# A change to a kernel

A Trainium2 kernel in Tile. Each change is traced through the code before it is run; then its result is given, and at the end why.

## The inputs

From the reference program:

~~~python
D_MODEL = 2048
BATCH = 1
SEQ = 256
DEPTH = 1
MOBA_HEADS = 8
MOBA_HEAD_DIM = 128
MOBA_WIDTH = MOBA_HEADS * MOBA_HEAD_DIM
MOBA_BLOCK = 256
MOBA_TOPK = 3
MOBA_Q_CHUNK = 64
PARTIAL_ROPE_DIM = MOBA_HEAD_DIM // 4
MLA_HEADS = 8
MLA_NOPE_DIM = 128
MLA_ROPE_DIM = 64
MLA_V_DIM = 128
MLA_Q_RANK = 512
MLA_KV_RANK = 256
MLA_WIDTH = MLA_HEADS * MLA_V_DIM
MLA_Q_BLOCK = 128
ROPE_THETA = 500000.0
D_FF = -(-8 * D_MODEL // (3 * 256)) * 256
EPS = 1e-6
N_BRANCHES = 2
IN_SIZES = (MOBA_WIDTH, MOBA_WIDTH, MOBA_WIDTH, MLA_Q_RANK, MLA_KV_RANK, MLA_ROPE_DIM, N_BRANCHES * D_MODEL)
IN_COLS = sum(IN_SIZES)
kernel_name = "hybrid_moba_mla_gated_block"
_drawn_inputs = setup_inputs
def setup_inputs(seed: int = 0) -> dict:
    key = jax.random.key(seed)
    ks = jax.random.split(key, 17)
    def dense(k, shape, fan_in):
        return jax.random.normal(k, shape, jnp.float32) * (fan_in ** -0.5)
    def gain(k, shape):
        return 1.0 + 0.02 * jax.random.normal(k, shape, jnp.float32)
    L = DEPTH
    return {
        "x": jax.random.normal(ks[0], (BATCH, SEQ, D_MODEL), jnp.float32),
        "positions": jnp.broadcast_to(jnp.arange(SEQ, dtype=jnp.int32), (BATCH, SEQ)),
        "attn_norm": gain(ks[1], (L, D_MODEL)),
        "w_in": dense(ks[2], (L, D_MODEL, IN_COLS), D_MODEL),
        "q_norm": gain(ks[3], (L, MLA_Q_RANK)),
        "w_uq": dense(ks[4], (L, MLA_Q_RANK, MLA_HEADS * (MLA_NOPE_DIM + MLA_ROPE_DIM)), MLA_Q_RANK),
        "kv_norm": gain(ks[5], (L, MLA_KV_RANK)),
        "w_ukv": dense(ks[6], (L, MLA_KV_RANK, MLA_HEADS * (MLA_NOPE_DIM + MLA_V_DIM)), MLA_KV_RANK),
        "w_branch_a": dense(ks[7], (L, MOBA_WIDTH, D_MODEL), MOBA_WIDTH),
        "w_branch_b": dense(ks[8], (L, MLA_WIDTH, D_MODEL), MLA_WIDTH),
        "w_out": dense(ks[9], (L, D_MODEL, D_MODEL), D_MODEL),
        "ffn_norm": gain(ks[10], (L, D_MODEL)),
        "w_gate": dense(ks[11], (L, D_MODEL, D_FF), D_MODEL),
        "w_up": dense(ks[12], (L, D_MODEL, D_FF), D_MODEL),
        "w_down": dense(ks[13], (L, D_FF, D_MODEL), D_FF),
        "final_norm": gain(ks[14], (D_MODEL,)),
    }
def setup_inputs(seed=0):
    import zlib
    import numpy as np
    out = dict(_drawn_inputs(seed))
    spreads = {}
    factors = {'attn_norm': 8.0, 'q_norm': 8.0, 'kv_norm': 8.0, 'ffn_norm': 3.927, 'final_norm': 2.786}
    for name, (base, spread) in spreads.items():
        noise = np.random.default_rng([zlib.crc32(name.encode()), seed]).standard_normal(out[name].shape)
        drawn = base * np.exp(spread * noise) if base else spread * noise
        out[name] = __import__('jax').numpy.asarray(drawn.astype(out[name].dtype))
    for name, factor in factors.items():
        out[name] = (out[name] * factor).astype(out[name].dtype)
    return out
~~~

## The kernel

This version passes the check below.

~~~python
import math
from contextlib import ExitStack
import numpy as np
import concourse.bass as bass
import concourse.tile as tile
from concourse import mybir
from concourse._compat import with_exitstack
from concourse.masks import make_identity
F32 = mybir.dt.float32
F32R = mybir.dt.float32r
I32 = mybir.dt.int32
AF = mybir.ActivationFunctionType
OP = mybir.AluOpType
P = 128
NT = 2
S = NT * P
D = 2048
DFF = 5632
HEADS = 8
QR, KVR, ROPE = 512, 256, 64
THETA = 500000.0
EPS = 1e-6
BIG = -3.0e38
SC_A = 128 ** -0.5
SC_B = 192 ** -0.5
CQ0 = 3 * 1024
CKV0 = CQ0 + QR
GA0 = CKV0 + KVR + ROPE
GB0 = GA0 + D
RAWS = 4
AHEAD = 3
START = 8
TAIL = 6
TSLOTS = 33
def _inv2pi_parts():
    from fractions import Fraction
    digits = "0.15915494309189533576888376337251436203445964574045644874766734405889679763422653509"
    r = Fraction(digits)
    parts = []
    for _ in range(5):
        e = math.floor(math.log2(float(abs(r))))
        q = Fraction(2) ** (e - 10)
        c = q * (r // q)
        parts.append(float(c))
        r -= c
    return parts
@with_exitstack
def block_kernel(ctx: ExitStack, tc, x, positions, attn_norm, w_in, q_norm, w_uq, kv_norm, w_ukv,
                 w_branch_a, w_branch_b, w_out, ffn_norm, w_gate, w_up, w_down, final_norm,
                 inv_freq, out):
    nc = tc.nc
    ctx.enter_context(tc.manual_schedule())
    consts = ctx.enter_context(tc.tile_pool(name="consts", bufs=1))
    rawp = ctx.enter_context(tc.tile_pool(name="raw", bufs=RAWS))
    splitp = ctx.enter_context(tc.tile_pool(name="split", bufs=AHEAD + 1))
    tpool = ctx.enter_context(tc.tile_pool(name="big", bufs=TSLOTS))
    work = ctx.enter_context(tc.tile_pool(name="work", bufs=2))
    psum = ctx.enter_context(tc.tile_pool(name="psum", bufs=4, space=bass.MemoryType.PSUM))
    def const(shape, name, dt=F32):
        return consts.tile(shape, dt, name=name)
    def big(shape, name, dt=F32):
        assert int(np.prod(shape[1:])) == 1024
        return tpool.tile(shape, dt, name=name, tag="T")
    def tps(shape, name):
        return psum.tile(shape, F32, name=name, tag="tp")
    f32 = lambda ap: ap.bitcast(F32)
    grow = [big([P, 1024], f"grow{i}")[:, :P] for i in range(2)]
    for g in grow:
        nc.vector.memset(g, 0.0)
    xt = [big([P, NT, 512], f"x{c}") for c in range(4)]
    def load_x(c0, n, eng):
        eng.dma_start(xt[c0 // 512][:, :, c0 % 512:c0 % 512 + n],
                      x[:, c0:c0 + n].rearrange("(t p) n -> p t n", p=P))
    load_x(0, 256, nc.scalar)
    warm = const([P, 1], "warm")
    nc.vector.memset(warm, 1.0)
    nc.scalar.activation(warm, warm, AF.Sqrt)
    ident = const([P, P], "ident")
    make_identity(nc, ident)
    posi = const([P, NT], "posi", I32)
    invf = const([P, 32], "invf")
    gcol = {"attn": 0, "q": 0, "kv": 4, "ffn": 6}
    def load_gain(key, g):
        n = g.shape[0] // P
        nc.sync.dma_start(grow[key != "attn"][gcol[key]:gcol[key] + n, :], g.rearrange("(k p) -> k p", p=P))
    load_gain("attn", attn_norm)
    mask = const([P, 3, P], "mask")
    nc.gpsimd.memset(mask, 0.0)
    for j in (0, 2):
        nc.gpsimd.affine_select(out=mask[:, j, :], in_=mask[:, j, :], pattern=[[-1, P]],
                                compare_op=OP.is_ge, fill=BIG, base=0, channel_multiplier=1)
    maskf = mask.rearrange("p a b -> p (a b)")
    gT = {}
    def gains(i):
        g = gT[i] = const([P, P], f"gT{i}")
        gps = tps([P, P], f"gps{i}")
        nc.tensor.transpose(gps, grow[i], ident)
        nc.vector.tensor_copy(g, gps)
    def gain(key, k):
        return gT[key != "attn"][:, gcol[key] + k: gcol[key] + k + 1]
    def rstd(ss, n, name):
        v, r, t = [const([P, NT], name + x) for x in ("_v", "", "_t")]
        def root():
            nc.vector.tensor_reduce(out=v, in_=ss, axis=mybir.AxisListType.X, op=OP.add)
            nc.vector.tensor_scalar(v, v, 1.0 / n, EPS, op0=OP.mult, op1=OP.add)
            nc.scalar.activation(t, v, AF.Sqrt)
        def invert():
            nc.vector.reciprocal(r, t)
            nc.vector.tensor_mul(t, r, r)
            nc.vector.tensor_mul(t, t, v)
            nc.vector.tensor_scalar(t, t, -0.5, 1.5, op0=OP.mult, op1=OP.add)
            nc.vector.tensor_mul(r, r, t)
        return r, root, invert
    junk = const([P, 512], "junk", mybir.dt.bfloat16)
    def sumsq(src, acc):
        nc.scalar.activation(junk[:, :src.shape[-1]], src, AF.Square, accum_out=acc)
    def split_out(src, hi, lo, scale=None):
        if scale is None:
            nc.scalar.copy(hi, src)
            nc.vector.tensor_sub(lo, src, f32(hi))
        else:
            nc.scalar.mul(hi, src, scale)
            nc.vector.scalar_tensor_tensor(lo, src, scale, f32(hi), op0=OP.mult, op1=OP.subtract)
    def transpose4(nat, hi, lo, name, key=None, k0=0, nk=4, j0=0):
        for j in range(j0, nk, 2):
            tp = tps([P, 2, S], f"{name}_tp{j}")
            for k in range(2):
                for t in range(NT):
                    nc.tensor.transpose(tp[:, k, t * P:(t + 1) * P],
                                        nat[:, t, (j + k) * P:(j + k + 1) * P], ident)
            if key is None:
                split_out(tp, hi[:, j:j + 2, :], lo[:, j:j + 2, :])
            else:
                gk = [gain(key, k0 + j + k) for k in range(2)]
                for k in range(2):
                    nc.scalar.mul(hi[:, j + k, :], tp[:, k, :], gk[k])
                for k in range(2):
                    nc.vector.scalar_tensor_tensor(lo[:, j + k, :], tp[:, k, :], gk[k], f32(hi[:, j + k, :]),
                                                   op0=OP.mult, op1=OP.subtract)
    def spread(d, nat, hi, lo, name, key=None, k0=0):
        for i in range(2):
            later(d + i, lambda i=i: transpose4(nat, hi, lo, name, key, k0, 2 * i + 2, 2 * i))
    def rope(o1, o2, x1, x2, c, s, shape, name):
        ts = [work.tile(shape, F32, name=f"{name}_{i}", tag=f"rope{i}", bufs=1) for i in range(4)]
        nc.vector.tensor_mul(ts[0], x1, c)
        nc.vector.tensor_mul(ts[1], x2, s)
        nc.vector.tensor_mul(ts[2], x2, c)
        nc.vector.tensor_mul(ts[3], x1, s)
        nc.vector.tensor_sub(o1, ts[0], ts[1])
        nc.vector.tensor_add(o2, ts[2], ts[3])
    rt = {}
    def rope_tables():
        v = nc.vector
        sh = [P, NT, 32]
        c = _inv2pi_parts()
        posf = const([P, NT], "posf")
        a, ah, al = const(sh, "ang"), const(sh, "angh", F32R), const(sh, "angl")
        scr = big([P, 1024], "turns")
        scr_i = big([P, 1024], "turns_i", I32)
        f = scr[:, 0:320].rearrange("p (i t f) -> p i t f", i=5, t=NT)
        fl = scr[:, 0:320].rearrange("p (i r) -> p i r", i=5)
        n_f, n_i = scr[:, 320:640], scr_i[:, 0:320]
        acc, tf = scr[:, 640:704], scr[:, 640:768]
        ti, tn = scr_i[:, 320:448], scr[:, 768:896]
        ahf = f32(ah)
        sc = const([P, 2, NT, 32], "sincos")
        sa = const([P, 2, NT, 16], "sincos_a")
        rt["sin"], rt["cos"] = sc[:, 0], sc[:, 1]
        rt["sin_a"], rt["cos_a"] = sa[:, 0], sa[:, 1]
        def angles():
            v.tensor_copy(posf, posi)
            for t in range(NT):
                v.tensor_scalar(a[:, t, :], invf, posf[:, t:t + 1], None, op0=OP.mult)
            v.tensor_copy(ah, a)
            v.tensor_sub(al, a, ahf)
        def products():
            for i, (src, j) in enumerate([(ahf, 0), (ahf, 1), (ahf, 2), (al, 0), (al, 1)]):
                v.tensor_scalar(f[:, i], src, c[j], None, op0=OP.mult)
            v.tensor_copy(n_i, scr[:, 0:320])
            v.tensor_copy(n_f, n_i)
            v.tensor_sub(scr[:, 0:320], scr[:, 0:320], n_f)
        def sums():
            v.tensor_add(acc, fl[:, 2], fl[:, 4])
            for src, j in ((ahf, 3), (ahf, 4), (al, 2), (al, 3)):
                v.scalar_tensor_tensor(acc, src.rearrange("p t f -> p (t f)"), c[j], acc, op0=OP.mult, op1=OP.add)
            for i in (1, 3, 0):
                v.tensor_add(acc, acc, fl[:, i])
        def wrap():
            v.tensor_scalar(scr[:, 704:768], acc, 0.25, None, op0=OP.add)
            v.tensor_copy(ti, tf)
            v.tensor_copy(tn, ti)
            v.tensor_sub(tf, tf, tn)
        def fold():
            for op, back in ((OP.is_gt, OP.subtract), (OP.is_lt, OP.add)):
                v.tensor_scalar(tn, tf, 0.5 if op == OP.is_gt else -0.5, None, op0=op)
                v.tensor_tensor(tf, tf, tn, op=back)
            v.tensor_scalar(tf, tf, 0.49999997, -0.49999997, op0=OP.min, op1=OP.max)
        def sines():
            nc.scalar.activation(sc.rearrange("p a t f -> p (a t f)"), tf, AF.Sin, scale=2.0 * math.pi)
            for i in range(2):
                v.tensor_copy(sa[:, i], sc[:, i].rearrange("p t (f two) -> p t f two", two=2)[:, :, :, 0])
        return [angles, products, sums, wrap, fold, sines]
    jobs = []
    def job(w, kt, lhs, done, name):
        jobs.append(dict(w=w, kt=kt, n=w.shape[1], lhs=lhs, done=done, name=name))
    later_q = {}
    now = [0]
    def later(d, fn):
        later_q.setdefault(now[0] + d, []).append(fn)
    def lhs_of(tiles_hi, tiles_lo):
        return lambda kt, t: (tiles_hi[kt // 4][:, kt % 4, t * P:(t + 1) * P],
                              tiles_lo[kt // 4][:, kt % 4, t * P:(t + 1) * P])
    ssx = const([P, NT, 4], "ssx")
    xh = [big([P, 4, S], f"xh{c}", F32R) for c in range(4)]
    xl = [big([P, 4, S], f"xl{c}", F32R) for c in range(4)]
    R = {}
    def x_piece(i):
        c, j = divmod(i, 2)
        transpose4(xt[c], xh[c], xl[c], f"xT{c}", "attn", 4 * c, 2 * j + 2, 2 * j)
    def x_squares(c):
        for t in range(NT):
            sumsq(xt[c][:, t, :], ssx[:, t, c:c + 1])
    xlhs = lhs_of(xh, xl)
    win = lambda c0, n: w_in[:, c0:c0 + n]
    def scaled(ps, nat, r, eng="v"):
        for t in range(NT):
            if eng == "v":
                nc.vector.tensor_scalar(nat[:, t], ps[t], r[:, t:t + 1], None, op0=OP.mult)
            else:
                nc.scalar.mul(nat[:, t], ps[t], r[:, t:t + 1])
    L = {}
    R["x"], x_root, x_invert = rstd(ssx, D, "rstd_x")
    ssq, sskv = const([P, NT, 1], "ss_q"), const([P, NT, 1], "ss_kv")
    R["q"], q_root, q_invert = rstd(ssq, QR, "rstd_q")
    R["kv"], kv_root, kv_invert = rstd(sskv, KVR, "rstd_kv")
    def cq_done(ps):
        nat = big([P, NT, 512], "cq")
        L["cqh"], L["cql"] = [big([P, 4, S], n, F32R) for n in ("cqh", "cql")]
        def leave():
            scaled(ps, nat, R["x"])
            for t in range(NT):
                sumsq(nat[:, t, :], ssq[:, t])
        later(3, leave)
        spread(6, nat, L["cqh"], L["cql"], "cqT", "q")
        later(6, q_root)
        later(8, q_invert)
    def ckv_done(ps):
        nat = big([P, NT, 512], "ckv")
        scaled(ps, nat[:, :, :KVR + ROPE], R["x"])
        for t in range(NT):
            sumsq(nat[:, t, :KVR], sskv[:, t])
        ckv = L["ckv"] = big([P, 2, 2, S], "ckvT", F32R)
        krp = const([P, NT, 2, P], "krp")
        nc.gpsimd.memset(krp, 0.0)
        kr = L["kr"] = big([P, 2, 2, S], "krT", F32R)
        a = nat[:, :, KVR:KVR + ROPE]
        def rotate():
            rope(krp[:, :, 0, 0:32], krp[:, :, 0, 32:64], a[:, :, 0:32], a[:, :, 32:64], rt["cos"], rt["sin"],
                 [P, NT, 32], "krope")
            nc.vector.tensor_copy(krp[:, :, 1, 64:128], krp[:, :, 0, 0:64])
        later(1, kv_root)
        later(2, lambda: transpose4(nat, ckv[:, 0], ckv[:, 1], "ckvT", "kv", nk=2))
        later(3, kv_invert)
        later(6, rotate)
        later(8, lambda: transpose4(krp.rearrange("p t v d -> p t (v d)"), kr[:, 0], kr[:, 1], "krT", nk=2))
    gates = {}
    def gate_done(key, c):
        def done(ps):
            nat = gates[key, c] = big([P, NT, 512], f"g{key}{c}")
            scaled(ps, nat, R["x"])
        return done
    def sigmoid(key, c):
        g = gates[key, c]
        nc.scalar.activation(g, g, AF.Sigmoid)
    yT = {}
    PT = [const([P, 2, 512], f"PT{i}", F32R) for i in range(2)]
    for p in PT:
        nc.gpsimd.memset(f32(p[:, :, 0:P]), 0.0)
    def attention(branch, h, passes, v_of, scale, d1=3, d2=2):
        st = {}
        def stage_s():
            ps = tps([P, NT, S], f"s{branch}{h}")
            for t in range(NT):
                mm = passes(t)
                for i, (l, r) in enumerate(mm):
                    nc.tensor.matmul(ps[:, t, :], lhsT=l, rhs=r, start=i == 0, stop=i == len(mm) - 1)
            s = work.tile([P, 384], F32, name=f"sm{branch}{h}", tag="s")
            mx = work.tile([P, NT], F32, name=f"mx{branch}{h}", tag="mx")
            rs = work.tile([P, NT], F32, name=f"rs{branch}{h}", tag="rs")
            sl = (slice(0, P), slice(P, 384))
            for t in range(NT):
                n = P * (t + 1)
                nc.vector.tensor_tensor_reduce(out=s[:, sl[t]], in0=ps[:, t, :n], in1=maskf[:, sl[t]], scale=1.0,
                                               scalar=BIG, op0=OP.add, op1=OP.max, accum_out=mx[:, t:t + 1])
            nc.vector.tensor_scalar(mx, mx, -scale, None, op0=OP.mult)
            for t in range(NT):
                nc.scalar.activation(s[:, sl[t]], s[:, sl[t]], AF.Exp, bias=mx[:, t:t + 1], scale=scale,
                                     accum_out=rs[:, t:t + 1])
            nc.vector.reciprocal(rs, rs)
            for t in range(NT):
                nc.vector.tensor_scalar(s[:, sl[t]], s[:, sl[t]], rs[:, t:t + 1], None, op0=OP.mult)
            st["p"] = s
            later(d1, stage_t)
        def stage_t():
            s = st["p"]
            tp = tps([P, 384], f"pT{branch}{h}")
            for i, j in enumerate((2, 0, 1)):
                nc.tensor.transpose(tp[:, i * P:(i + 1) * P], s[:, j * P:(j + 1) * P], ident)
            pt = st["pt"] = PT[h % 2]
            split_out(tp, pt[:, 0, P:512], pt[:, 1, P:512])
            later(d2, stage_y)
        def stage_y():
            yp = tps([P, S], f"y{branch}{h}")
            pt = st["pt"]
            i = 0
            for kt in range(NT):
                vh, vl = v_of(kt)
                r = slice(256, 512) if kt == 0 else slice(0, 256)
                for l, q in ((vh, 0), (vl, 0), (vh, 1)):
                    nc.tensor.matmul(yp, lhsT=l, rhs=pt[:, q, r], start=i == 0, stop=i == 5)
                    i += 1
            yh, yl = yT[branch]
            split_out(yp, yh[h // 4][:, h % 4, :], yl[h // 4][:, h % 4, :])
        stage_s()
    def three(lh, ll, rh, rl):
        return [(lh, rh), (lh, rl), (ll, rh)]
    def new_y(b):
        yT[b] = ([big([P, 4, S], f"y{b}h{i}", F32R) for i in range(2)],
                 [big([P, 4, S], f"y{b}l{i}", F32R) for i in range(2)])
    def uq_done(c):
        def done(ps):
            nat = big([P, NT, 512], f"qn{c}")
            n4 = nat[:, :, :384]
            scaled(ps, n4, R["q"], "a")
            hv = n4.rearrange("p t (h d) -> p t h d", h=2)
            qrn = work.tile([P, NT, 2, ROPE], F32, name=f"qrn{c}", tag="qrn", bufs=1)
            qn = L["qn", c] = big([P, 2, 2, S], f"qnT{c}", F32R)
            if c % 2 == 0:
                L["qr", c // 2] = big([P, 2, 2, S], f"qrT{c}", F32R)
            qr = L["qr", c // 2][:, c % 2]
            def rotate():
                for t in range(NT):
                    cs = rt["cos"][:, t, None, :].to_broadcast([P, 2, 32])
                    sn = rt["sin"][:, t, None, :].to_broadcast([P, 2, 32])
                    rope(qrn[:, t, :, 0:32], qrn[:, t, :, 32:64], hv[:, t, :, 128:160], hv[:, t, :, 160:192],
                         cs, sn, [P, 2, 32], f"qrope{c}{t}")
            def nope_T():
                tp = tps([P, 2, S], f"qn_tp{c}")
                for j in range(2):
                    for t in range(NT):
                        nc.tensor.transpose(tp[:, j, t * P:(t + 1) * P], nat[:, t, j * 192:j * 192 + P], ident)
                split_out(tp, qn[:, 0], qn[:, 1])
            def rope_T():
                tp = tps([P, S], f"qr_tp{c}")
                for t in range(NT):
                    nc.tensor.transpose(tp[:, t * P:(t + 1) * P], qrn[:, t].rearrange("p h d -> p (h d)"), ident)
                split_out(tp, qr[:, 0], qr[:, 1])
            later(2, nope_T)
            later(4, rotate)
            later(6, rope_T)
        return done
    def ukv_done(c):
        def done(ps):
            kn = work.tile([P, NT, 2, P], F32, name=f"kn{c}", tag="kn", bufs=1)
            vt = L["v", c] = big([P, 2, NT, 2 * P], f"v{c}", F32R)
            r = R["kv"]
            for t in range(NT):
                pv = ps[t].rearrange("p (h d) -> p h d", h=2)
                nc.scalar.mul(kn[:, t], pv[:, :, :P], r[:, t:t + 1])
                vv = vt.rearrange("p l t (h d) -> p l t h d", h=2)
                split_out(pv[:, :, P:], vv[:, 0, t], vv[:, 1, t], r[:, t:t + 1])
            kT = L["kn", c] = big([P, 2, 2, S], f"knT{c}", F32R)
            def go():
                tp = tps([P, 2, S], f"kn_tp{c}")
                for j in range(2):
                    for t in range(NT):
                        nc.tensor.transpose(tp[:, j, t * P:(t + 1) * P], kn[:, t, j, :], ident)
                split_out(tp, kT[:, 0], kT[:, 1])
            later(2, go)
            if c == 0:
                new_y("b")
            for j in range(2):
                later(7 + 3 * j, lambda j=j: mla_head(c, j))
        return done
    def mla_head(c, j):
        qn, kn, qr, kr, v = L["qn", c], L["kn", c], L["qr", c // 2][:, c % 2], L["kr"], L["v", c]
        def passes(t):
            q = slice(t * P, (t + 1) * P)
            return (three(qn[:, 0, j, q], qn[:, 1, j, q], kn[:, 0, j], kn[:, 1, j])
                    + three(qr[:, 0, q], qr[:, 1, q], kr[:, 0, j], kr[:, 1, j]))
        attention("b", 2 * c + j, passes,
                  lambda kt: (v[:, 0, kt, j * P:(j + 1) * P], v[:, 1, kt, j * P:(j + 1) * P]), SC_B)
    def qk_done(key, c):
        def done(ps):
            nat = big([P, NT, 512], f"{key}a{c}")
            scaled(ps, nat, R["x"], "a")
            hv = nat.rearrange("p t (h d) -> p t h d", h=4)
            def rotate(t):
                cs = rt["cos_a"][:, t, None, :].to_broadcast([P, 4, 16])
                sn = rt["sin_a"][:, t, None, :].to_broadcast([P, 4, 16])
                rope(hv[:, t, :, 0:16], hv[:, t, :, 16:32], hv[:, t, :, 0:16], hv[:, t, :, 16:32],
                     cs, sn, [P, 4, 16], f"{key}rope{c}{t}")
            hi, lo = L[key, c] = [big([P, 4, S], f"{key}T{l}{c}", F32R) for l in "hl"]
            for t in range(NT):
                later(4 + t, lambda t=t: rotate(t))
            spread(7, nat, hi, lo, f"{key}T{c}")
        return done
    def v_done(c):
        def done(ps):
            hi, lo = L["va", c] = [big([P, NT, 512], f"va{l}{c}", F32R) for l in "hl"]
            for t in range(NT):
                split_out(ps[t], hi[:, t], lo[:, t], R["x"][:, t:t + 1])
            if c == 0:
                new_y("a")
            for j in range(4):
                later(2 + 4 * j, lambda j=j: moba_head(c, j))
        return done
    def moba_head(c, j):
        (qh, ql), (kh, kl), (vh, vl) = L["q", c], L["k", c], L["va", c]
        def passes(t):
            q = slice(t * P, (t + 1) * P)
            return three(qh[:, j, q], ql[:, j, q], kh[:, j], kl[:, j])
        attention("a", 4 * c + j, passes,
                  lambda kt: (vh[:, kt, j * P:(j + 1) * P], vl[:, kt, j * P:(j + 1) * P]), SC_A)
    def wb_done(c):
        def done(ps):
            g = gates["b", c]
            for t in range(NT):
                nc.vector.tensor_mul(g[:, t], ps[t], g[:, t])
        return done
    mh, ml, hh, hl = [], [], [], []
    ssh = const([P, NT, 4], "ssh")
    ssf = const([P, NT, 4], "ssf")
    R["h"], h_root, h_invert = rstd(ssh, D, "rstd_h")
    def wa_done(c):
        def done(ps):
            a, b = gates["a", c], gates["b", c]
            for t in range(NT):
                nc.vector.tensor_mul(a[:, t], ps[t], a[:, t])
            nc.vector.tensor_add(b, a, b)
            mh.append(big([P, 4, S], f"mh{c}", F32R))
            ml.append(big([P, 4, S], f"ml{c}", F32R))
            spread(2, b, mh[c], ml[c], f"mT{c}")
        return done
    def wout_done(c):
        def done(ps):
            h = xt[c]
            for t in range(NT):
                nc.vector.tensor_add(h[:, t], ps[t], h[:, t])
                sumsq(h[:, t], ssh[:, t, c:c + 1])
            hh.append(big([P, 4, S], f"hh{c}", F32R))
            hl.append(big([P, 4, S], f"hl{c}", F32R))
            spread(2, h, hh[c], hl[c], f"hT{c}", "ffn", 4 * c)
            if c == 3:
                later(3, h_root)
                later(5, h_invert)
        return done
    ah, al_ = [], []
    def gate_ff_done(c):
        def done(ps):
            s = L["sil", c] = big([P, NT, 512], f"sil{c}")
            for t in range(NT):
                nc.scalar.activation(s[:, t], ps[t], AF.Silu, scale=R["h"][:, t:t + 1])
        return done
    def up_done(c):
        def done(ps):
            s = L["sil", c]
            for t in range(NT):
                nc.vector.scalar_tensor_tensor(s[:, t], ps[t], R["h"][:, t:t + 1], s[:, t], op0=OP.mult, op1=OP.mult)
            ah.append(big([P, 4, S], f"ah{c}", F32R))
            al_.append(big([P, 4, S], f"al{c}", F32R))
            spread(2, s, ah[c], al_[c], f"aT{c}")
        return done
    def load_gfin():
        gf = L["gf"] = [big([P, 2, 512], f"gf{i}") for i in range(2)]
        for i in range(2):
            nc.sync.dma_start(gf[i].rearrange("p a b -> p (a b)"),
                              final_norm[i * 1024:(i + 1) * 1024].partition_broadcast(P))
    vf = const([P, NT], "vf")
    o_dram = out.rearrange("(t p) n -> p t n", p=P)
    def down_done(c):
        def done(ps):
            h = xt[c]
            for t in range(NT):
                nc.vector.tensor_add(h[:, t], ps[t], h[:, t])
                sumsq(h[:, t], ssf[:, t, c:c + 1])
                nc.vector.tensor_mul(h[:, t], h[:, t], L["gf"][c // 2][:, c % 2])
        return done
    def begin_norm():
        nc.vector.tensor_reduce(out=vf, in_=ssf[:, :, 0:3], axis=mybir.AxisListType.X, op=OP.add)
        nc.vector.tensor_scalar(vf, vf, EPS * D, None, op0=OP.add)
        nc.scalar.activation(warm, warm, AF.Sqrt)
    def last_done(t, ps):
        h, g = xt[3], L["gf"][1][:, 1]
        v, r, u, ss = [const([P, n], f"{x}_f{t}") for x, n in (("v", 1), ("r", 1), ("u", 1), ("ss", 2))]
        for i in range(2):
            sl = slice(256 * i, 256 * i + 256)
            nc.vector.tensor_add(h[:, t, sl], ps[:, sl], h[:, t, sl])
            sumsq(h[:, t, sl], ss[:, i:i + 1])
        nc.vector.tensor_scalar(v, ss[:, 0:1], ss[:, 1:2], vf[:, t:t + 1], op0=OP.add, op1=OP.add)
        nc.scalar.activation(u, v, AF.Sqrt, scale=1.0 / D)
        nc.vector.reciprocal(r, u)
        nc.vector.scalar_tensor_tensor(u, r, v, r, op0=OP.mult, op1=OP.mult)
        nc.vector.tensor_scalar(u, u, -0.5 / D, 1.5, op0=OP.mult, op1=OP.add)
        nc.vector.tensor_mul(r, r, u)
        for c in (0, 1, 3, 2):
            hc = xt[c][:, t]
            if c == 0:
                nc.vector.tensor_scalar(hc, hc, r, None, op0=OP.mult)
            elif c == 3:
                nc.vector.scalar_tensor_tensor(hc, hc, r, g, op0=OP.mult, op1=OP.mult)
            else:
                nc.scalar.mul(hc, hc, r)
            nc.sync.dma_start(o_dram[:, t, c * 512:(c + 1) * 512], hc)
    job(win(CQ0, QR), 16, xlhs, cq_done, "cq")
    def gate_job(key, c):
        job(win((GA0 if key == "a" else GB0) + 512 * c, 512), 16, xlhs, gate_done(key, c), f"g{key}{c}")
    gate_job("b", 0)
    job(win(CKV0, KVR + ROPE), 16, xlhs, ckv_done, "ckv")
    fill = [lambda: gate_job("b", 2), lambda: gate_job("b", 3),
            lambda: job(win(0, 512), 16, xlhs, qk_done("q", 0), "q0"),
            lambda: job(win(1024, 512), 16, xlhs, qk_done("k", 0), "k0")]
    gate_job("b", 1)
    for c in range(4):
        job(w_uq[:, 384 * c:384 * (c + 1)], 4,
            lambda kt, t: (L["cqh"][:, kt, t * P:(t + 1) * P], L["cql"][:, kt, t * P:(t + 1) * P]),
            uq_done(c), f"uq{c}")
        job(w_ukv[:, 512 * c:512 * (c + 1)], 2,
            lambda kt, t: (L["ckv"][:, 0, kt, t * P:(t + 1) * P], L["ckv"][:, 1, kt, t * P:(t + 1) * P]),
            ukv_done(c), f"ukv{c}")
        fill[c]()
    job(win(2048, 512), 16, xlhs, v_done(0), "v0")
    ylhs = lambda b: (lambda kt, t: lhs_of(*yT[b])(kt, t))
    for c in range(4):
        job(w_branch_b[:, 512 * c:512 * (c + 1)], 8, ylhs("b"), wb_done(c), f"wb{c}")
    job(win(512, 512), 16, xlhs, qk_done("q", 1), "q1")
    job(win(1536, 512), 16, xlhs, qk_done("k", 1), "k1")
    job(win(2560, 512), 16, xlhs, v_done(1), "v1")
    for c in range(4):
        gate_job("a", c)
    for c in range(4):
        job(w_branch_a[:, 512 * c:512 * (c + 1)], 8, ylhs("a"), wa_done(c), f"wa{c}")
    for c in range(4):
        job(w_out[:, 512 * c:512 * (c + 1)], 16, lhs_of(mh, ml), wout_done(c), f"wo{c}")
    for c in range(11):
        job(w_gate[:, 512 * c:512 * (c + 1)], 16, lhs_of(hh, hl), gate_ff_done(c), f"ga{c}")
        job(w_up[:, 512 * c:512 * (c + 1)], 16, lhs_of(hh, hl), up_done(c), f"up{c}")
    for c in range(4):
        job(w_down[:, 512 * c:512 * (c + 1)], 44, lhs_of(ah, al_), down_done(c), f"dn{c}")
    groups, steps = [], []
    for jb in jobs:
        jb["step0"] = len(steps)
        k0 = 0
        while k0 < jb["kt"]:
            nk = min(2 if len(groups) < 2 else 4, jb["kt"] - k0)
            gi = len(groups)
            groups.append((jb, k0, nk))
            for k in range(k0, k0 + nk, 2):
                steps.append(dict(job=jb, k0=k, g=gi, off=k - k0, end=k + 2 >= k0 + nk, toks=(0, 1), src=len(steps)))
            k0 += nk
    tail = steps[-TAIL:]
    steps[-TAIL:] = [dict(st, toks=(t,)) for t in range(NT) for st in tail]
    step_of = {jb["name"]: jb["step0"] for jb in jobs}
    def at(name, d, fn):
        later_q.setdefault(step_of[name] + d, []).append(fn)
    raws, splits = {}, {}
    def load(g):
        if g >= len(groups):
            return
        jb, k0, nk = groups[g]
        t = rawp.tile([P, 4, 512], F32, name=f"raw{g}", tag="raw")
        v = t[:, :nk, :jb["n"]]
        nc.sync.dma_start(v, jb["w"][k0 * P:(k0 + nk) * P, :].rearrange("(k p) n -> p k n", p=P))
        raws[g] = v
    def split(s):
        if s >= len(steps) or steps[s]["src"] != s:
            return
        st = steps[s]
        n = st["job"]["n"]
        v = raws[st["g"]][:, st["off"]:st["off"] + 2, :]
        if len(st["toks"]) < NT:
            hi, lo = big([P, 2, 512], f"wh{s}", F32R), big([P, 2, 512], f"wl{s}", F32R)
        else:
            hi = splitp.tile([P, 2, 512], F32R, name=f"wh{s}", tag="wh")[:, :, :n]
            lo = splitp.tile([P, 2, 512], F32R, name=f"wl{s}", tag="wl")[:, :, :n]
        nc.scalar.copy(hi, v)
        nc.vector.tensor_sub(lo, v, f32(hi))
        splits[s] = (hi, lo)
        if st["end"]:
            del raws[st["g"]]
            load(st["g"] + RAWS)
    load(0)
    load_x(256, 256, nc.sync)
    load(1)
    load_x(512, 512, nc.sync)
    load(2)
    load_x(1024, 512, nc.sync)
    load_x(1536, 512, nc.sync)
    for g in range(3, RAWS):
        load(g)
    nc.sync.dma_start(posi, positions.rearrange("(t p) -> p t", p=P), allow_slow_non_contiguous=True)
    nc.sync.dma_start(invf, inv_freq.partition_broadcast(P))
    for key, g in (("q", q_norm), ("kv", kv_norm), ("ffn", ffn_norm)):
        load_gain(key, g)
    gains(0)
    x_piece(0)
    ready = [0]
    def split_until(s):
        while ready[0] <= s:
            split(ready[0])
            ready[0] += 1
    split_until(1)
    for i in range(1, 8):
        at("cq", i - 1, lambda i=i: x_piece(i))
    at("cq", 7, lambda: gains(1))
    angles, products, sums, wrap, fold, sines = rope_tables()
    for name, i, fn in (("gb0", 1, angles), ("gb0", 3, products), ("gb0", 4, sums), ("gb1", 1, wrap),
                        ("gb1", 3, fold), ("gb1", 4, sines)):
        at(name, i, fn)
    for c in range(4):
        at("cq", 3 + c, lambda c=c: x_squares(c))
        at("wb0", c, lambda c=c: sigmoid("b", c))
        at("wa0", c, lambda c=c: sigmoid("a", c))
    at("cq", 8, x_root)
    at("cq", 9, x_invert)
    at("dn0", 0, load_gfin)
    at("dn3", 6, begin_norm)
    accs = {}
    for s, st in enumerate(steps):
        now[0] = s
        if s >= START:
            split_until(s + AHEAD)
        for fn in later_q.pop(s, ()):
            fn()
        if s < START:
            split_until(s + 2)
        jb, k0, n = st["job"], st["k0"], st["job"]["n"]
        if k0 == 0:
            accs = [psum.tile([P, 512], F32, name=f"acc{s}_{t}", tag="acc")[:, :n] for t in range(NT)]
        hi, lo = splits[st["src"]]
        last = k0 + 2 >= jb["kt"]
        for k in range(2):
            for t in st["toks"]:
                lh, ll = jb["lhs"](k0 + k, t)
                nc.tensor.matmul(accs[t], lhsT=lh, rhs=hi[:, k], start=k0 + k == 0, stop=False)
                nc.tensor.matmul(accs[t], lhsT=ll, rhs=hi[:, k], start=False, stop=False)
        for t in st["toks"]:
            for k in range(2):
                lh, _ = jb["lhs"](k0 + k, t)
                nc.tensor.matmul(accs[t], lhsT=lh, rhs=lo[:, k], start=False, stop=last and k == 1)
        if last and jb is jobs[-1]:
            last_done(st["toks"][0], accs[st["toks"][0]])
        elif last:
            jb["done"](accs)
    assert not later_q, sorted(later_q)
_INS = ["x", "positions", "attn_norm", "w_in", "q_norm", "w_uq", "kv_norm", "w_ukv", "w_branch_a", "w_branch_b",
        "w_out", "ffn_norm", "w_gate", "w_up", "w_down", "final_norm"]
def kernel(**inputs):
    import concourse.bacc as _bacc
    from concourse.bass_utils import run_bass_kernel_spmd as _run
    nc = _bacc.Bacc("TRN2", target_bir_lowering=False, num_devices=1, dynamic_dma_scratch_size=1024)
    arrays, args = {}, []
    for name in _INS:
        a = np.ascontiguousarray(inputs[name])
        if name != "final_norm":
            a = a[0]
        arrays[f"in_{name}_dram"] = a
    arrays["in_inv_freq_dram"] = (THETA ** (-np.arange(0, ROPE, 2) / ROPE)).astype(np.float32)
    for name, a in arrays.items():
        args.append(nc.dram_tensor(name, a.shape, mybir.dt.from_np(a.dtype), kind="ExternalInput").ap())
    args.append(nc.dram_tensor("out_0_dram", (S, D), F32, kind="ExternalOutput").ap())
    with tile.TileContext(nc) as tc:
        block_kernel(tc, *args)
    r = _run(nc, [arrays], core_ids=[0])
    return r.results[0]["out_0_dram"].reshape(1, S, D)
~~~

## The check

Each version is built for the chip and then run in the instruction-level simulator with its race detector on. The run must end, and the outputs must be finite and agree with the reference within bounds. A version can fail by a data race, a semaphore race, a deadlock, NaN or inf, wrong values, a read of memory that it has not written, or a refusal by the build. The simulator fills memory that was never written with NaN and refuses most reads of bytes that still belong to an earlier tile. Tile gives a tile its slot at its first write; tiles of one tag take their slots in the order in which the code first writes them, while other ready work may be reordered; a deadlock over slots is found when the kernel is built.

## Change 1, to the kernel above

~~~diff
--- before.py
+++ after.py
@@ -121,7 +121,7 @@
         else:
             nc.scalar.mul(hi, src, scale)
             nc.vector.scalar_tensor_tensor(lo, src, scale, f32(hi), op0=OP.mult, op1=OP.subtract)
-    def transpose4(nat, hi, lo, name, key=None, k0=0, nk=4, j0=0):
+    def transpose4(nat, hi, lo, name, key=None, k0=0, nk=4, j0=0, first=False):
         for j in range(j0, nk, 2):
             tp = tps([P, 2, S], f"{name}_tp{j}")
             for k in range(2):
@@ -133,7 +133,10 @@
             else:
                 gk = [gain(key, k0 + j + k) for k in range(2)]
                 for k in range(2):
-                    nc.scalar.mul(hi[:, j + k, :], tp[:, k, :], gk[k])
+                    if first:
+                        nc.vector.tensor_scalar(hi[:, j + k, :], tp[:, k, :], gk[k], None, op0=OP.mult)
+                    else:
+                        nc.scalar.mul(hi[:, j + k, :], tp[:, k, :], gk[k])
                 for k in range(2):
                     nc.vector.scalar_tensor_tensor(lo[:, j + k, :], tp[:, k, :], gk[k], f32(hi[:, j + k, :]),
                                                    op0=OP.mult, op1=OP.subtract)
@@ -216,7 +219,7 @@
     R = {}
     def x_piece(i):
         c, j = divmod(i, 2)
-        transpose4(xt[c], xh[c], xl[c], f"xT{c}", "attn", 4 * c, 2 * j + 2, 2 * j)
+        transpose4(xt[c], xh[c], xl[c], f"xT{c}", "attn", 4 * c, 2 * j + 2, 2 * j, first=i == 0)
     def x_squares(c):
         for t in range(NT):
             sumsq(xt[c][:, t, :], ssx[:, t, c:c + 1])
@@ -250,19 +253,29 @@
         for t in range(NT):
             sumsq(nat[:, t, :KVR], sskv[:, t])
         ckv = L["ckv"] = big([P, 2, 2, S], "ckvT", F32R)
-        krp = const([P, NT, 2, P], "krp")
-        nc.gpsimd.memset(krp, 0.0)
-        kr = L["kr"] = big([P, 2, 2, S], "krT", F32R)
+        krn = const([P, NT, ROPE], "krn")
+        krs = big([P, 2, NT, 2, 2, ROPE], "krs", F32R)[:, 0]
+        kr = L["kr"] = big([P, 2, 2, S], "krT", F32R)[:, 0]
         a = nat[:, :, KVR:KVR + ROPE]
         def rotate():
-            rope(krp[:, :, 0, 0:32], krp[:, :, 0, 32:64], a[:, :, 0:32], a[:, :, 32:64], rt["cos"], rt["sin"],
+            rope(krn[:, :, 0:32], krn[:, :, 32:64], a[:, :, 0:32], a[:, :, 32:64], rt["cos"], rt["sin"],
                  [P, NT, 32], "krope")
-            nc.vector.tensor_copy(krp[:, :, 1, 64:128], krp[:, :, 0, 0:64])
+            for i in range(2):
+                nc.scalar.copy(krs[:, :, 0, i, :], krn)
+            for i in range(2):
+                nc.vector.tensor_sub(krs[:, :, 1, i, :], krn, f32(krs[:, :, 0, 0, :]))
+        def turn():
+            tp = tps([P, 2, S], "kr_tp")
+            for l in range(2):
+                for t in range(NT):
+                    nc.tensor.transpose(tp[:, l, t * P:(t + 1) * P],
+                                        f32(krs[:, t, l]).rearrange("p i d -> p (i d)"), ident)
+            nc.scalar.copy(kr, tp)
         later(1, kv_root)
         later(2, lambda: transpose4(nat, ckv[:, 0], ckv[:, 1], "ckvT", "kv", nk=2))
         later(3, kv_invert)
         later(6, rotate)
-        later(8, lambda: transpose4(krp.rearrange("p t v d -> p t (v d)"), kr[:, 0], kr[:, 1], "krT", nk=2))
+        later(8, turn)
     gates = {}
     def gate_done(key, c):
         def done(ps):
@@ -288,9 +301,9 @@
             mx = work.tile([P, NT], F32, name=f"mx{branch}{h}", tag="mx")
             rs = work.tile([P, NT], F32, name=f"rs{branch}{h}", tag="rs")
             sl = (slice(0, P), slice(P, 384))
-            for t in range(NT):
-                n = P * (t + 1)
-                nc.vector.tensor_tensor_reduce(out=s[:, sl[t]], in0=ps[:, t, :n], in1=maskf[:, sl[t]], scale=1.0,
+            nc.vector.tensor_add(s[:, sl[0]], ps[:, 0, :P], maskf[:, sl[0]])
+            for t, src, add in ((0, ps[:, 0, P:], s[:, sl[0]]), (1, ps[:, 1, :], maskf[:, sl[1]])):
+                nc.vector.tensor_tensor_reduce(out=s[:, sl[t]], in0=src, in1=add, scale=1.0,
                                                scalar=BIG, op0=OP.add, op1=OP.max, accum_out=mx[:, t:t + 1])
             nc.vector.tensor_scalar(mx, mx, -scale, None, op0=OP.mult)
             for t in range(NT):
@@ -322,8 +335,10 @@
             yh, yl = yT[branch]
             split_out(yp, yh[h // 4][:, h % 4, :], yl[h // 4][:, h % 4, :])
         stage_s()
-    def three(lh, ll, rh, rl):
-        return [(lh, rh), (lh, rl), (ll, rh)]
+    def scores(t, lh, ll, k):
+        if t == 0:
+            return [(l, k[:, :, 0:P]) for l in (lh, ll)]
+        return [(lh, k[:, 0]), (lh, k[:, 1]), (ll, k[:, 0])]
     def new_y(b):
         yT[b] = ([big([P, 4, S], f"y{b}h{i}", F32R) for i in range(2)],
                  [big([P, 4, S], f"y{b}l{i}", F32R) for i in range(2)])
@@ -334,6 +349,7 @@
             scaled(ps, n4, R["q"], "a")
             hv = n4.rearrange("p t (h d) -> p t h d", h=2)
             qrn = work.tile([P, NT, 2, ROPE], F32, name=f"qrn{c}", tag="qrn", bufs=1)
+            qrs = work.tile([P, NT * 2, 2, ROPE], F32R, name=f"qrs{c}", tag="qrs", bufs=1)
             qn = L["qn", c] = big([P, 2, 2, S], f"qnT{c}", F32R)
             if c % 2 == 0:
                 L["qr", c // 2] = big([P, 2, 2, S], f"qrT{c}", F32R)
@@ -344,6 +360,8 @@
                     sn = rt["sin"][:, t, None, :].to_broadcast([P, 2, 32])
                     rope(qrn[:, t, :, 0:32], qrn[:, t, :, 32:64], hv[:, t, :, 128:160], hv[:, t, :, 160:192],
                          cs, sn, [P, 2, 32], f"qrope{c}{t}")
+                flat = qrn.rearrange("p t h d -> p (t h) d")
+                split_out(flat, qrs[:, :, 0], qrs[:, :, 1])
             def nope_T():
                 tp = tps([P, 2, S], f"qn_tp{c}")
                 for j in range(2):
@@ -351,10 +369,12 @@
                         nc.tensor.transpose(tp[:, j, t * P:(t + 1) * P], nat[:, t, j * 192:j * 192 + P], ident)
                 split_out(tp, qn[:, 0], qn[:, 1])
             def rope_T():
-                tp = tps([P, S], f"qr_tp{c}")
-                for t in range(NT):
-                    nc.tensor.transpose(tp[:, t * P:(t + 1) * P], qrn[:, t].rearrange("p h d -> p (h d)"), ident)
-                split_out(tp, qr[:, 0], qr[:, 1])
+                tp = tps([P, 2, S], f"qr_tp{c}")
+                for j in range(2):
+                    for t in range(NT):
+                        nc.tensor.transpose(tp[:, j, t * P:(t + 1) * P],
+                                            f32(qrs[:, 2 * t + j]).rearrange("p l d -> p (l d)"), ident)
+                nc.scalar.copy(qr, tp)
             later(2, nope_T)
             later(4, rotate)
             later(6, rope_T)
@@ -386,8 +406,8 @@
         qn, kn, qr, kr, v = L["qn", c], L["kn", c], L["qr", c // 2][:, c % 2], L["kr"], L["v", c]
         def passes(t):
             q = slice(t * P, (t + 1) * P)
-            return (three(qn[:, 0, j, q], qn[:, 1, j, q], kn[:, 0, j], kn[:, 1, j])
-                    + three(qr[:, 0, q], qr[:, 1, q], kr[:, 0, j], kr[:, 1, j]))
+            rope_part = [(qr[:, j, q], kr[:, :, 0:P])] if t == 0 else [(qr[:, j, q], kr[:, l]) for l in range(2)]
+            return scores(t, qn[:, 0, j, q], qn[:, 1, j, q], kn[:, :, j]) + rope_part
         attention("b", 2 * c + j, passes,
                   lambda kt: (v[:, 0, kt, j * P:(j + 1) * P], v[:, 1, kt, j * P:(j + 1) * P]), SC_B)
     def qk_done(key, c):
@@ -400,10 +420,18 @@
                 sn = rt["sin_a"][:, t, None, :].to_broadcast([P, 4, 16])
                 rope(hv[:, t, :, 0:16], hv[:, t, :, 16:32], hv[:, t, :, 0:16], hv[:, t, :, 16:32],
                      cs, sn, [P, 4, 16], f"{key}rope{c}{t}")
-            hi, lo = L[key, c] = [big([P, 4, S], f"{key}T{l}{c}", F32R) for l in "hl"]
+            if key == "q":
+                T = L[key, c] = [big([P, 4, S], f"{key}T{l}{c}", F32R) for l in "hl"]
+            else:
+                T = L[key, c] = [big([P, 2, 2, S], f"{key}T{i}{c}", F32R) for i in range(2)]
             for t in range(NT):
                 later(4 + t, lambda t=t: rotate(t))
-            spread(7, nat, hi, lo, f"{key}T{c}")
+            if key == "q":
+                spread(7, nat, T[0], T[1], f"{key}T{c}")
+            else:
+                for i in range(2):
+                    later(7 + i, lambda i=i: transpose4(nat[:, :, 256 * i:], T[i][:, 0], T[i][:, 1],
+                                                        f"{key}T{c}{i}", nk=2))
         return done
     def v_done(c):
         def done(ps):
@@ -416,10 +444,10 @@
                 later(2 + 4 * j, lambda j=j: moba_head(c, j))
         return done
     def moba_head(c, j):
-        (qh, ql), (kh, kl), (vh, vl) = L["q", c], L["k", c], L["va", c]
+        (qh, ql), kt, (vh, vl) = L["q", c], L["k", c], L["va", c]
         def passes(t):
             q = slice(t * P, (t + 1) * P)
-            return three(qh[:, j, q], ql[:, j, q], kh[:, j], kl[:, j])
+            return scores(t, qh[:, j, q], ql[:, j, q], kt[j // 2][:, :, j % 2])
         attention("a", 4 * c + j, passes,
                   lambda kt: (vh[:, kt, j * P:(j + 1) * P], vl[:, kt, j * P:(j + 1) * P]), SC_A)
     def wb_done(c):
@@ -639,11 +667,11 @@
             accs = [psum.tile([P, 512], F32, name=f"acc{s}_{t}", tag="acc")[:, :n] for t in range(NT)]
         hi, lo = splits[st["src"]]
         last = k0 + 2 >= jb["kt"]
-        for k in range(2):
-            for t in st["toks"]:
-                lh, ll = jb["lhs"](k0 + k, t)
-                nc.tensor.matmul(accs[t], lhsT=lh, rhs=hi[:, k], start=k0 + k == 0, stop=False)
-                nc.tensor.matmul(accs[t], lhsT=ll, rhs=hi[:, k], start=False, stop=False)
+        for i in range(2):
+            for k in range(2):
+                for t in st["toks"]:
+                    nc.tensor.matmul(accs[t], lhsT=jb["lhs"](k0 + k, t)[i], rhs=hi[:, k],
+                                     start=i == 0 and k0 + k == 0, stop=False)
         for t in st["toks"]:
             for k in range(2):
                 lh, _ = jb["lhs"](k0 + k, t)
~~~

### Trace

1. The hunks in order.
- `transpose4` gains `first`; with it, `hi` is written by VectorE instead of ScalarE. `x_piece(0)` sets it.
- `ckv_done`: `krp` (2048 B) goes, with its GpSimd memset. `krn` (512 B, consts) and `krs` (one "T" slot) come; `kr` becomes the first half of its slot; `turn` replaces a `transpose4`.
- `attention`: a `tensor_add` precedes the two reduces.
- `three` becomes `scores`, with a `[P, 2, 128]` moving operand at t=0.
- `uq_done`: `qrs` (work, bufs=1, 2048 B), a split in `rotate`, four transposes in `rope_T`.
- `mla_head`, `qk_done`, `moba_head` use the new layouts.
- Main loop: the hi matmuls are reordered, all `lh` before all `ll`.

2. `first=True`: `nc.vector.tensor_scalar(hi[:, j + k, :], tp[:, k, :], gk[k], None, op0=OP.mult)`. There is one PSUM tensor input and a `[P, 1]` fp32 scalar in SBUF, which VectorE may take. Output is F32R in SBUF, as `v.tensor_copy(ah, a)` already writes. `lo` then subtracts the `hi` actually stored, so the sum is unchanged. `gT[0]` is written by `gains(0)` just before `x_piece(0)`.

3. `krs` shape: 2·2·2·2·64 = 1024 elements, so `big`'s assert holds. `[:, 0]` leaves `[P, NT, 2, 2, 64]`, indices t, l, i, d. Is every byte read also written? The copies write `krs[:, :, 0, i, :]` for i=0,1; the subtractions write `krs[:, :, 1, i, :]` for i=0,1. All four (l, i) pairs are covered for both t. The unused half of the slot has no reader.

4. `turn`: for l, t, `krs[:, t, l]` flattens to 128 contiguous columns, i then d. The transpose puts k_l on partitions 0–63 and again on 64–127, at `tp[:, l, t*128:...]`. `tp` is 2·256·4 = 2048 B, one bank. Each transpose fills its own 128 columns and nothing accumulates across them. `nc.scalar.copy(kr, tp)` has `[P, 2, 256]` on both sides and reads PSUM on ScalarE. The values already carry F32R rounding, so the second rounding changes nothing.

5. Step timing. cq is steps 0–7, gb0 8–15, ckv 16–23, gb1 24–31. `ckv_done` runs at now=23: `rotate` at 29, `turn` at 31. `sines` is at gb1+4 = 28, before `rotate` reads `rt["cos"]`. The first `kr` reader is `mla_head(0,0)`: uq0 is 32–33, ukv0 is 34, so the head runs at 41. The write comes first.

6. Does the extra "T" slot exhaust 33? `krs` is first written at 29 and last read at 31. Live then: xt 4, xh and xl 8, cqh/cql 2, gb0 1, the ckv natural tile 1, ckvT 1, krs 1, kr 1, gb1 1: about 20. The turns tiles ended at 28. After step 31 `krs` is released, and later peaks match the old counts: the k tiles are two slots as before, qr one per pair as before. No slot cycle arises here.

7. SBUF bytes. T: 33·4096 = 135168. raw: 4·8192 = 32768. split: 8·4096 = 32768. Sum 200704. Larger consts: ident 512, invf 128, mask 1536, gT 1024, junk 1024, ang trio 768, sincos 512, sincos_a 256, krn 512, PT 8192: 14464. About 29 tiny consts at 32 B each: 928. work: s 3072, mx and rs 128, rope 1024, qrn 1024, qrs 2048, kn 2048: 9344. Total 225440. The Trainium skill's SBUF page gives 224 KiB = 229376 active; the code sets the DMA scratch to 1024, leaving 228352. About 2.9 KB remains; net growth is 512 B.

8. `qrs`: `flat` is `[P, 4, 64]` with index 2t+h, and `qrs[:, :, 0]` is `[P, 4, 64]`. The split comes after the t loop, so both `rope` calls have written `qrn`. `rope_T` transposes `qrs[:, 2 * t + j]`: columns l·64+d, so partitions 0–63 hold q hi and 64–127 q lo of head j. `nc.scalar.copy(qr, tp)` matches `qr` as `[P, 2, S]`. With bufs=1: c=0 writes at 33+4 = 37 and reads at 39; gb2 is 35–42, uq1 43–44, so c=1 writes at 48. The middle and last trips have a similar gap, since each fill job is eight steps.

9. Rope product: `qr[:, j, q]` against `kr[:, l]` contracts 128 partitions: qh·k_l + ql·k_l. Over l=0,1 that is the full product. The old `three` dropped only ql·kl, so the result is slightly more exact. The old version selected the head by zero rows in `krp`; now `qr[:, j]` selects it, so the removed memset has no remaining purpose.

10. `scores`, t=0: `k[:, :, 0:P]` has 2·128 = 256 moving columns; the output `ps[:, 0, :]` has 256. Columns 0–127 receive (lh+ll)·kh, 128–255 receive (lh+ll)·kl. Do the halves get joined? `tensor_add(s[:, sl[0]], ps[:, 0, :P], maskf[:, sl[0]])`, then the reduce adds `ps[:, 0, P:]` to that. Scores plus mask result, the mask is added once, and the maximum is taken over the completed sum. Each VectorE instruction has one PSUM input. In place `out`/`in1` are the same elements.

11. Is a 3-D moving operand against a 2-D output legal? The partition is dim 0, and later dims are element steps (512 elements for kn, 2 counts), within one tile. Count 256 ≤ 512. The hardware form carries several step/count pairs. The Trainium skill does not say whether a builder compares shapes rather than counts, so this is residual risk.

12. PSUM flags in `stage_s`: t=0 and t=1 share one bank. The t=0 group begins with `start` over all 256 columns and finishes before the t=1 group starts. The PSUM page says a later first matmul clears bits, not data; nothing adds to t=0 afterwards. In t=0, all matmuls span the same 256 columns. For MLA there are three, for MoBA two; `stop` falls on the last. For t=1 the count is 3+2 or 3.

13. `qk_done` for k: `T[i]` is `[P, 2, 2, S]`, and `transpose4(nat[:, :, 256 * i:], T[i][:, 0], T[i][:, 1], ..., nk=2)` runs only j=0, reading columns 256i+0..255: heads 2i, 2i+1. `moba_head` takes `kt[j // 2][:, :, j % 2]`: j=0 gives T[0] head 0, j=3 gives T[1] head 1, `[P, 2, S]` over l. The `lambda kt` parameter shadows the list only inside itself. k1's transposes land at its end+7 and +8; v1 ends at +8 and heads start at +10. No use of `three` or `krp` remains.

14. Main loop: for each t the first matmul is i=0, k=0 with `start` true only at k0=0, since `i == 0 and k0 + k == 0`. At i=1 start is False, so `ll` adds. `accs[0]` and `accs[1]` are separate banks. A middle trip (k0=4) never starts; the last stops on the lo pass. The tail with one tok behaves alike. `jb["lhs"](...)[i]` indexes a pair.

15. Cross-engine order: `rotate` alternates VectorE, ScalarE, VectorE on tracked tiles, and each producer is emitted before its consumer, so no cyclic wait appears.

16. Weighing: no fault was found in values, flags, slots or coverage. The riskiest new access is the strided `k[:, :, 0:P]` moving operand, closed by the matching 256 columns and by the `tensor_add` plus reduce that rejoin the halves. A shape check in the build is the main remaining doubt. The forecast is a pass.

Verdict before the run: it passes the check (chance of passing: 88 in 100).

### Result

The version passed the check.

## Why change 1 passed

A near version was refused by the build:

~~~text
ValueError: Not enough space for pool "work" with 9.125 kb per partition, max_allocated=0 in MemoryType.SB. There was 7.8125 kb per partition left
  Pool allocated at kernel.py:57
  line 701, in kernel: block_kernel(tc, *args)
~~~

From that version to this one:

~~~diff
--- before.py
+++ after.py
@@ -255,6 +255,6 @@
         ckv = L["ckv"] = big([P, 2, 2, S], "ckvT", F32R)
         krn = const([P, NT, ROPE], "krn")
-        krs = const([P, NT, 2, 2, ROPE], "krs", F32R)
-        kr = L["kr"] = const([P, 2, S], "krT", F32R)
+        krs = big([P, 2, NT, 2, 2, ROPE], "krs", F32R)[:, 0]
+        kr = L["kr"] = big([P, 2, 2, S], "krT", F32R)[:, 0]
         a = nat[:, :, KVR:KVR + ROPE]
         def rotate():
~~~

The change could most easily have broken on SBUF space. It adds `qrs` to the work pool (4·2·64·4 = 2048 B) and needs room for `krs` and `kr`.

The lines that keep it right are `krs = big([P, 2, NT, 2, 2, ROPE], "krs", F32R)[:, 0]` and `kr = L["kr"] = big([P, 2, 2, S], "krT", F32R)[:, 0]`. Each borrows one of the 33 slots that `tpool` already owns, so the pool does not grow.

The near version made both with `const`: 2·2·2·64·4 = 2048 B and 2·256·4 = 2048 B, 4096 B of permanent space. Its message asks 9.125 kb (9344 B) for "work" with 7.8125 kb (8000 B) left, a shortfall of 1344 B. Giving back 4096 B leaves 12096 B, so the pool fits with 2752 B spare. The rule, that a pool must fit in what is left per partition, comes from the message.

Slots suffice: `krs` is written at step 29 and last read at 31, with about 20 slots live.

The values hold too: `tensor_add` and the t=0 reduce join the two 128-column halves, and `qr[:, j]` picks the head by stacked hi and lo rows.

The trace in hindsight. Step 7 decided it, with step 6 for the slots. Its work total of 9344 B is exactly the message's 9.125 kb.

Step 7's "About 2.9 KB remains" is false: the message implies 2752 B. The trace's 200704, 928 and 14464 plus 4096 give 220192, and 8000 left makes 228192, which is 160 B under its 228352. No printed line itemises those 160 B.

The other counts checked hold, among them steps 29, 31 and 41, the 256 moving columns, and 3, 2 and 5 matmuls.

The pass settles step 11's doubt for build and simulator: the 3-D moving operand against a 2-D output was accepted. Step 16 ranked that first, although space was the tight place. The chip was not run.

To carry over. When a change moves small tiles between a constants pool and slots of an existing tagged pool, add every pool in bytes per partition, and check that the borrowed slots are free over the tiles' life.
